# A change to a kernel

A Trainium2 kernel in Tile. Each change is traced through the code before it is run; then its result is given, and at the end why.

## The inputs

From the reference program:

~~~python
D_MODEL = 1024
BATCH = 1
SEQ = 1024
DEPTH = 2
DEC_BATCH = 8
DEC_SEQ = 8
PAST_LEN = 512
PAGE_SIZE = 128
N_META = 16
N_A_LAYERS = DEPTH // 2
N_B_LAYERS = DEPTH - N_A_LAYERS
H_A = 8
DK_A = D_MODEL // (2 * H_A)
DV_A = D_MODEL // H_A
CHUNK_A = 64
GATE_CAP = 15.0
H_B = 16
DH_B = D_MODEL // H_B
Q_BLOCK = 128
D_FF = -(-8 * D_MODEL // (3 * 256)) * 256
EPS = 1e-6
kernel_name = 'fox_mlstm_yoco_step'
_drawn_inputs = setup_inputs
def setup_inputs(seed: int = 0) -> dict:
    key = jax.random.key(seed)
    ks = jax.random.split(key, 32)
    f32 = jnp.float32
    n_pages = PAST_LEN // PAGE_SIZE
    n_phys = (DEC_BATCH * n_pages * 5) // 4
    HK, HV, HD = H_A * DK_A, H_A * DV_A, H_B * DH_B
    def nrm(k, shape, scale=1.0):
        return jax.random.normal(k, shape, f32) * scale
    def gain(k, shape):
        return 1.0 + 0.05 * jax.random.normal(k, shape, f32)
    page_table = jax.random.permutation(ks[8], n_phys)[:DEC_BATCH * n_pages].reshape(DEC_BATCH, n_pages).astype(jnp.int32)
    return {
        'x_prompt': nrm(ks[0], (BATCH, SEQ, D_MODEL)),
        'x_sample': nrm(ks[1], (DEC_BATCH, DEC_SEQ, D_MODEL)),
        'state_C': nrm(ks[2], (N_A_LAYERS, DEC_BATCH, H_A, DK_A, DV_A), 0.5),
        'state_n': nrm(ks[3], (N_A_LAYERS, DEC_BATCH, H_A, DK_A), 0.5),
        'state_m': nrm(ks[4], (N_A_LAYERS, DEC_BATCH, H_A)),
        'cache_k': nrm(ks[5], (n_phys, PAGE_SIZE, H_B, DH_B)),
        'cache_v': nrm(ks[6], (n_phys, PAGE_SIZE, H_B, DH_B)),
        'cache_logf': jax.nn.log_sigmoid(3.0 + nrm(ks[7], (n_phys, PAGE_SIZE, H_B))),
        'page_table': page_table,
        'meta_tokens': nrm(ks[9], (N_META, D_MODEL)),
        'norm_a': gain(ks[10], (N_A_LAYERS, D_MODEL)),
        'w_in_a': nrm(ks[11], (N_A_LAYERS, D_MODEL, 2 * HK + 2 * HV + 2 * H_A), D_MODEL ** -0.5),
        'b_ig_a': nrm(ks[12], (N_A_LAYERS, H_A), 0.5),
        'b_fg_a': 3.0 + nrm(ks[13], (N_A_LAYERS, H_A), 0.5),
        'mh_norm_a': gain(ks[14], (N_A_LAYERS, H_A, DV_A)),
        'w_out_a': nrm(ks[15], (N_A_LAYERS, HV, D_MODEL), HV ** -0.5),
        'norm_kv': gain(ks[16], (D_MODEL,)),
        'w_kvf': nrm(ks[17], (D_MODEL, 2 * HD + H_B), D_MODEL ** -0.5),
        'b_fg_b': 3.0 + nrm(ks[18], (H_B,), 0.5),
        'k_norm_b': gain(ks[19], (DH_B,)),
        'norm_b': gain(ks[20], (N_B_LAYERS, D_MODEL)),
        'w_qo_b': nrm(ks[21], (N_B_LAYERS, D_MODEL, HD + D_MODEL), D_MODEL ** -0.5),
        'q_norm_b': gain(ks[22], (N_B_LAYERS, DH_B)),
        'w_out_b': nrm(ks[23], (N_B_LAYERS, HD, D_MODEL), HD ** -0.5),
        'norm_ffn': gain(ks[24], (DEPTH, D_MODEL)),
        'w_gate_up': nrm(ks[25], (DEPTH, D_MODEL, 2 * D_FF), D_MODEL ** -0.5),
        'w_down': nrm(ks[26], (DEPTH, D_FF, D_MODEL), D_FF ** -0.5),
        'norm_final': gain(ks[27], (D_MODEL,)),
    }
def setup_inputs(seed=0):
    import zlib
    import numpy as np
    out = dict(_drawn_inputs(seed))
    spreads = {}
    factors = {'cache_logf': 2.945, 'norm_b': 8.0, 'q_norm_b': 8.0}
    for name, (base, spread) in spreads.items():
        noise = np.random.default_rng([zlib.crc32(name.encode()), seed]).standard_normal(out[name].shape)
        drawn = base * np.exp(spread * noise) if base else spread * noise
        out[name] = __import__('jax').numpy.asarray(drawn.astype(out[name].dtype))
    for name, factor in factors.items():
        out[name] = (out[name] * factor).astype(out[name].dtype)
    return out
~~~

## The kernel

This version passes the check below. Parts that the changes do not touch are left out, as marked.

~~~python
from contextlib import ExitStack
import concourse.bass as bass
import concourse.tile as tile
from concourse import mybir
from concourse.masks import make_identity
F32 = mybir.dt.float32
F32R = mybir.dt.float32r
I32 = mybir.dt.int32
AF = mybir.ActivationFunctionType
ALU = mybir.AluOpType
AX = mybir.AxisListType
PSUM = bass.MemoryType.PSUM
DRAM = bass.MemoryType.DRAM
P = 128
D = 1024
KT = D // P
NB, NQ = 8, 8
NS = NB * NQ
NM = 16
SEQ = 1024
T0 = NS + NM
T = T0 + SEQ
NP = NM + SEQ
TT = [(0, T0)] + [(T0 + P * i, T0 + P * (i + 1)) for i in range(SEQ // P)]
NT = len(TT)
GRP = [(0, 1, 2), (3, 4, 5), (6, 7, 8)]
TS = [(TT[g[0]][0], TT[g[-1]][1]) for g in GRP]
SL = max(b - a for a, b in TS)
HA, DK, DV = 8, 64, 128
HB, DH = 16, 64
DFF = 2816
NF = DFF // P
PAGE, NPG = 128, 4
PAST = PAGE * NPG
EPS = 1e-6
CAP = 15.0
# ... lines 37 to 42 stand in the diff
        self.n = 0
    def pool(self, name, bufs=1, **kw):
        if kw.get("space") is not DRAM:
            kw.setdefault("reuse_waits", "tile")
        return self.tc.tile_pool(name=name, bufs=bufs, **kw)
    def uid(self, s):
        self.n += 1
        return f"{s}_{self.n}"
    def mm3(self, ps, sh, sl, mh, ml, first, last):
        mm = self.nc.tensor.matmul
        mm(ps, sh, mh, start=first, stop=False)
        mm(ps, sh, ml, start=False, stop=False)
        mm(ps, sl, mh, start=False, stop=last)
    def consts(self):
        nc, I = self.nc, self.I
        c = self.ctx.enter_context(self.pool("const"))
        self.dram = self.ctx.enter_context(self.tc.tile_pool(name="scr", bufs=1, space=DRAM))
# ... lines 60 to 62 left out
        self.ones = c.tile([P, P], F32, name="ones")
        nc.vector.memset(self.ones, 1.0)
        self.eps = c.tile([P, 1], F32, name="eps")
        nc.vector.memset(self.eps, EPS)
        self.gain = c.tile([P, NG], F32, name="gain")
# ... lines 68 to 84 left out
    def load_w(self, pieces, g=None, nk=KT, keep=None):
        nc = self.nc
        n = sum(p.shape[1] for p in pieces)
        new = lambda pool, nm, dt, bufs: pool.tile([P, max(nk * n, self.wmin)], dt, name=self.uid(nm), tag=nm, bufs=bufs)[
            :, : nk * n].rearrange("p (k n) -> p k n", k=nk)
        if self.slots:
            x = self.slot
            cut = lambda t: t[:, : nk * n].rearrange("p (k n) -> p k n", k=nk)
            raw = cut(self.slots[x % 2])
            self.slot += 1
        else:
            raw = new(self.wp, "wraw", F32, self.wbufs[0])
        if self.slots and not keep:
            hi, lo = (cut(self.slots[y]) for y in (2 + x % 4, 6 + x % 4))
        else:
            pool, bufs = (keep, 1) if keep else (self.wp, self.wbufs[1])
            hi, lo = (new(pool, nm, F32R, bufs) for nm in ("whi", "wlo"))
        o = 0
        for p in pieces:
            w = p.shape[1]
            nc.sync.dma_start(raw[:, :, o : o + w], p.rearrange("(k p) n -> p k n", p=P))
            o += w
        if g is None:
            self.split(raw, hi, lo)
        else:
            for k in range(nk):
                gk = self.gain[:, g + k : g + k + 1]
                nc.scalar.activation(hi[:, k], raw[:, k], AF.Copy, scale=gk)
                nc.vector.scalar_tensor_tensor(out=lo[:, k], in0=raw[:, k], scalar=gk, in1=hi[:, k].bitcast(F32),
                                               op0=ALU.mult, op1=ALU.subtract)
        return hi, lo
    def split(self, src, hi, lo):
        self.nc.scalar.copy(hi, src)
        self.nc.vector.tensor_tensor(out=lo, in0=src, in1=hi.bitcast(F32), op=ALU.subtract)
# ... lines 119 to 134 left out
    def new_x(self, t):
        n = TS[t][1] - TS[t][0]
        self.X[t] = tuple(
            self.xp.tile([P, KT, n], F32R, name=self.uid(f"x{t}{s}"), tag=f"x{t}{s}") for s in "hl"
        )
        return self.X[t]
    def x_tile(self, i, k):
# ... lines 142 to 144 left out
        xh, xl = self.X[t]
        return xh[:, k, a:b], xl[:, k, a:b]
    def fm_cols(self, ps, wh, wl, t):
        xh, xl = self.X[t]
        for k in range(KT):
            self.mm3(ps, wh[:, k, :], wl[:, k, :], xh[:, k, :], xl[:, k, :], k == 0, k == KT - 1)
    def tm_proj(self, pieces, g, pp, tag, bufs, evac, then=None):
# ... lines 152 to 156 left out
        for i, (t0, t1) in enumerate(TT):
            m = t1 - t0
            ps = pp.tile([P, 512], F32, name=self.uid("tmps"), tag=tag, bufs=bufs)
            for k in range(KT):
                wh, wl = halves[k // 4]
                xh, xl = self.x_tile(i, k)
                self.mm3(ps[:m, :n], xh, xl, wh[:, k % 4, :], wl[:, k % 4, :], k == 0, k == KT - 1)
# ... lines 164 to 166 left out
    def add_sq(self, H, t, m, sp, x):
        nc = self.nc
        t0, t1 = TS[t]
        n = t1 - t0
        if x == 0:
            self.sums[t] = sp.tile([P, SL], F32, name=self.uid("ns"), tag="ns", bufs=2)
            nc.scalar.activation(self.sums[t][:, :n], H[t][:, m], AF.Square)
            return
        sq = sp.tile([P, SL], F32, name=self.uid("nq"), tag="nq", bufs=2)[:, :n]
# ... lines 176 to 182 stand in the diff
        ps = pp.tile([P, 512], F32, name=self.uid("nps"), tag="n")
        nc.tensor.matmul(ps[:, :n], self.ones, self.sums[t][:, :n], start=True, stop=True)
        r = sp.tile([P, SL], F32, name=self.uid("nr"), tag="nr")[:, :n]
        nc.scalar.activation(r, ps[:, :n], AF.Sqrt, scale=1.0 / D, bias=self.eps)
        for i in GRP[t]:
            yield
# ... lines 189 to 197 stand in the diff
                for k in range(2):
                    nc.vector.scalar_tensor_tensor(
                        out=y[:, k], in0=H[t][:, 2 * z + k], scalar=self.gain[:, g + 2 * z + k : g + 2 * z + k + 1],
                        in1=r, op0=ALU.mult, op1=ALU.mult)
            nc.scalar.copy(xh[:, ks, :], y)
            yield
            nc.vector.tensor_tensor(out=xl[:, ks, :], in0=y, in1=xh[:, ks, :].bitcast(F32), op=ALU.subtract)
    def run(self):
        nc, tc, I, O, ctx = self.nc, self.tc, self.I, self.O, self.ctx
        self.consts()
        self.hD = self.dram.tile([P, KT, T], F32, name="hD")
        self.X = {}
        self.wmin = 0
        self.slots = None
        cy, cb = ExitStack(), ExitStack()
        with ExitStack() as c1:
            self.xp = c1.enter_context(self.pool("x"))
            with ExitStack() as c2:
                vp = c2.enter_context(self.pool("vH"))
                vt = [vp.tile([P, 3 * HA * (DV + 1)], F32, name=f"vA{t}") for t in range(3)]
                heads = self.phase_a(vt)
                H = [v[:, : KT * (t1 - t0)].rearrange("p (k n) -> p k n", k=KT) for v, (t0, t1) in zip(vt, TS)]
                self.mlp(H, I["w_out_a"][0], 0, heads, cb)
            ys = cy.enter_context(self.pool("yS")).tile([P, KT, T0], F32, name="yS")
            self.phase_b(ys, cy.enter_context(self.pool("wg7")), cb)
            self.attend_prompt(ys)
            cy.close()
            hp = c1.enter_context(self.pool("H"))
            H = [hp.tile([P, KT, t1 - t0], F32, name=f"Ht{t}") for t, (t0, t1) in enumerate(TS)]
            self.mlp(H, I["w_out_b"][0], 1)
# ... lines 228 to 235 stand in the diff
            wp = cw.enter_context(self.pool(self.uid("slots"), side="right"))
            self.slot = 0
# ... lines 238 to 243 stand in the diff
                load = lambda e, t: e.dma_start(H[t], self.hD[:, :, TS[t][0] : TS[t][1]])
                ws = []
                for m in range(KT):
                    cut = lambda a: a[:, : KT * P].rearrange("p (k n) -> p k n", k=KT)
                    if cb:
                        raw = wp.tile([P, KT, P], F32, name=self.uid("woraw"), tag="raw", bufs=1) if m < 4 else cut(slots[m % 2])
                    else:
                        raw = cut(slots[1 - m % 2])
                    nc.sync.dma_start(raw, w[:, m * P : (m + 1) * P].rearrange("(k p) n -> p k n", p=P))
                    if (m < 4) == bool(cb):
                        both = wp.tile([P, 2, KT, P], F32R, name=self.uid("wo2"), tag="both", bufs=4)
                        ws.append((both[:, 0], both[:, 1]))
                    else:
                        ws.append((cut(slots[2 + m % 4]), cut(slots[6 + m % 4])))
                    self.split(raw, *ws[m])
                    t = m // 3
                    if m in (1, 4, 7) and (t == 0 or not heads):
                        load(nc.gpsimd if heads else nc.sync, t)
                def unit(t, m, x):
                    n = TS[t][1] - TS[t][0]
                    ps = pp.tile([P, 512], F32, name=self.uid("pops"), tag="po")
# ... lines 265 to 271 stand in the diff
                    for x in range(3):
                        unit(0, x, x)
                        for _ in range(2):
                            gate(1)
                    while gate(1):
                        pass
                    load(nc.gpsimd, 1)
                    H2 = [2]
                    for t, m in ((0, 3), (1, 0), (1, 1), (0, 4), (1, 2), (0, 5), (1, 3), (0, 6), (1, 4), (0, 7), (1, 5),
                                 (1, 6), (1, 7)):
                        unit(t, m, m)
                        if not gate(2) and H2:
                            load(nc.gpsimd, H2.pop())
                    run = (x for t in range(2) for x in norm(t))
                else:
                    for m in range(KT):
                        unit(0, m, m)
                    run = norm(0)
                    for m in range(KT):
                        unit(1, m, m)
                        next(run, None)
# ... lines 293 to 318 stand in the diff
        return f
    return deco
@_add(Net)
def load_x(self):
    nc, I = self.nc, self.I
    with self.pool("lx", bufs=2) as lp, self.pool("lxp", bufs=2, space=PSUM) as pp:
        gr = lp.tile([P, D], F32, name="gr", bufs=1)
        nc.scalar.dma_start(gr, I["norm_a"][0].partition_broadcast(P))
        for i, (t0, t1) in enumerate(TT):
            n = t1 - t0
            if i % 3 == 0:
                self.new_x(i // 3)
            xin = lp.tile([P, D], F32, name="xin", bufs=3)
# ... lines 332 to 336 left out
            xn = lp.tile([P, D], F32, name="xn")
# ... lines 338 to 344 left out
            for g in range(2):
                ks = slice(4 * g, 4 * g + 4)
# ... lines 347 to 351 left out
                xh, xl = self.X[i // 3]
# ... lines 353 to 361 left out
    nc, I, O = self.nc, self.I, self.O
# ... lines 363 to 373 left out
        self.fin = (tm, den, ssq)
# ... lines 375 to 392 left out
        pp = c3.enter_context(self.pool("ppA", bufs=2, space=PSUM))
# ... lines 394 to 432 left out
        def heads(gp, pp, tag="gh", op=None):
# ... lines 434 to 454 left out
    nc, I = self.nc, self.I
# ... lines 456 to 468 left out
        on = sp.tile([P, PAST], F32, name="cso")
        ps = pp.tile([P, 512], F32, name="csps")
        for n in range(NPG):
            nc.tensor.transpose(ps[:, n * P : n * P + P], lp[:, n].rearrange("p b h -> p (b h)"), self.ident)
        nc.scalar.activation(lt, ps, AF.Copy, scale=-1.0)
# ... lines 474 to 480 left out
    nc, I, O = self.nc, self.I, self.O
    tm, den, ssq = self.fin
    if True:
        bias = kp.tile([P, 16], F32, name="gbias")
# ... lines 485 to 593 left out
    nc, I, O = self.nc, self.I, self.O
# ... lines 595 to 597 left out
        for _ in range(n):
            next(fill, None)
    C = [kp.tile([P, 4, DV + 1], F32, name=f"C{a}") for a in range(3)]
    E = mybir.EngineType
# ... lines 602 to 606 left out
        load = lambda i: self.chunk_load(i, sets[i % 3], *args)
# ... lines 608 to 663 left out
    ps = pp.tile([P, P], F32, name="nnp", tag="cps")
# ... lines 665 to 671 left out
def chunk_load(self, i, rp, pp, kp, C, v, qkD, eD, wD, tm, eb=None):
    nc = self.nc
    t0, t1 = TT[i]
# ... lines 675 to 685 left out
    return dict(qk=qk, eb=eb, qw=qw, kw=kw)
@_add(Net)
def first_load(self, R, sp):
    nc, I = self.nc, self.I
# ... lines 690 to 703 left out
    ps = pp.tile([P, 512], F32, name="n0p", tag="sps")
# ... lines 705 to 753 left out
        ps = pp.tile([P, 2, DV + 1], F32, name=f"cp{i}{z}", tag="cps")
# ... lines 755 to 766 left out
def chunk_out(self, i, R, rp, pp, kp, C, v, qkD, eD, wD, tm, den, ssq, f, sp=None, exp=None):
# ... lines 768 to 770 left out
    at, qw = R["eb"], R["qw"]
    W = 96
    nps = []
    def done(ps, g, hs):
        hx = slice(hs[0], hs[0] + 3, 2)
        nc.vector.tensor_copy(den[:L, i, hx], ps[:L, :, DV])
        if i == 0:
            y = R["y"][g]
            nc.scalar.copy(y[:L], ps[:L, :, :DV])
            nps.append((y, hx))
        else:
            nc.scalar.copy(v(i)[:L, hx, :DV], ps[:L, :, :DV])
    new = lambda g: pp.tile([P, 2, DV + 1], F32, name=f"nps{i}{g}", tag="nps")
# ... lines 784 to 856 left out
    ps = pp.tile([P, P], F32, name="nnp", tag="cps")
# ... lines 858 to 864 left out
def norm_heads(self, t, v, rp):
# ... lines 866 to 875 left out
    nc.scalar.activation(f, f, AF.Sqrt, scale=1.0 / DV, bias=self.eps)
    yield
    nc.vector.reciprocal(f, f)
    nc.vector.tensor_tensor(out=f, in0=f, in1=rd, op=ALU.mult)
    for x, i in enumerate(GRP[t]):
        L = TT[i][1] - TT[i][0]
        nc.vector.tensor_tensor(
            out=v(i)[:L, :, :DV], in0=v(i)[:L, :, :DV], in1=f[:L, x, :].unsqueeze(2).broadcast_to([L, HA, DV]),
            op=ALU.mult)
        yield
@_add(Net)
def gate_head(self, t, h, v, og, gp, pp, tag):
    nc = self.nc
    yh, yl = self.X[t] if h else self.new_x(t)
    g0, g1 = TS[t]
    n = g1 - g0
    ps = pp.tile([P, 512], F32, name=self.uid("ghps"), tag=tag)
    for i in GRP[t]:
        t0, t1 = TT[i]
        nc.tensor.transpose(ps[:, t0 - g0 : t1 - g0], v(i)[: t1 - t0, h, :DV], self.ident[: t1 - t0, : t1 - t0])
    y = gp.tile([P, SL], F32, name=self.uid("yg"), tag="yg", bufs=3)
    nc.vector.scalar_tensor_tensor(out=y[:, :n], in0=ps[:, :n], scalar=self.gain[:, G_MH + h : G_MH + h + 1],
# ... lines 898 to 974 stand in the diff
    self.nc.scalar.dma_start(g, self.I["norm_final"].partition_broadcast(P))
    return g
@_add(Net)
def final(self, H, t, gr, sp, pools):
    nc, O = self.nc, self.O
    pp, pn = pools
    s0 = TS[t][0]
    ss = pn.tile([P, 512], F32, name=self.uid("fss"), tag="n")
    r = sp.tile([P, 3], F32, name=self.uid("fr"), tag="fr", bufs=2)
    nc.vector.memset(r, 1.0)
    tiles = [(x, i, TT[i][0], TT[i][1]) for x, i in enumerate(GRP[t])]
    turned = []
# ... lines 987 to 994 stand in the diff
            if (x, g) == (0, 1):
                for y, _, a, b in tiles:
                    nc.tensor.matmul(ss[: b - a, y : y + 1], self.sums[t][:, a - s0 : b - s0], self.ones[:, 0:1],
                                     start=True, stop=True)
                    nc.scalar.activation(r[: b - a, y : y + 1], ss[: b - a, y : y + 1], AF.Sqrt, scale=1.0 / D,
                                         bias=self.eps[: b - a])
                nc.vector.reciprocal(r, r)
            if x == 0 and g == 0:
                continue
            for xx, gg in (((0, 0), (0, 1)) if x == 0 else ((x, g),)):
# ... lines 1005 to 1017 stand in the diff
    self.value_scratch()
# ... lines 1019 to 1028 stand in the diff
                self.mm3(ps[:m, :256], xh, xl, wh[:, k % 4, :], wl[:, k % 4, :], k == 0, k == KT - 1)
            nc.scalar.copy(vs[:m, x], ps[:m, :256])
            for _ in norm:
                pass
        self.value_rows(vs, 3 * t, slice(0, 256))
@_add(Net)
def value_scratch(self):
    scr = lambda n, s: self.dram.tile(s, F32, name=n)
    self.vD = scr("vD", [NP, D])
    self.vsD = scr("vsD", [NS, D])
@_add(Net)
def value_rows(self, t, i0, cs):
    O = self.O
    n = t.shape[1]
    flat = lambda a: a.rearrange("t h d -> t (h d)")
    for po, so in ((flat(O["p_v"][0]), flat(O["s_v"].rearrange("b t h d -> (b t) h d"))), (self.vD, self.vsD)):
# ... lines 1045 to 1051 left out
def phase_b(self, ys, w7, cb):
    nc, I, O = self.nc, self.I, self.O
# ... lines 1054 to 1062 left out
    with self.pool("fb", bufs=2) as fp, self.pool("fbp", bufs=2, space=PSUM) as pp:
# ... lines 1064 to 1076 left out
        flat = lambda a: a.rearrange("t h d -> t (h d)")
# ... lines 1078 to 1096 left out
                raw = fp.tile([P, NT, 256], F32, name=self.uid("raw"), tag="raw")
                nc.gpsimd.memset(raw[NS:, 0, :], 0.0)
                ss = fp.tile([P, NT, 4], F32, name=self.uid("ss"), tag="ss")
# ... lines 1100 to 1146 left out
        w0 = gate(0)
        n = TS[0][1]
        ps = pp.tile([P, 512], F32, name="og0ps", tag="b", bufs=4)
# ... lines 1150 to 1174 left out
        with self.tc.manual_schedule(engines={mybir.EngineType.PE}):
# ... lines 1176 to 1179 left out
    self.slots = None
@_add(Net)
def forget(self, lf):
    nc, I, O = self.nc, self.I, self.O
# ... lines 1184 to 1200 left out
        on = fp.tile([HB, NP], F32, name="onB")
# ... lines 1202 to 1205 left out
        ps = pp.tile([P, 8, HB], F32, name="fgcq", tag="fg")
# ... lines 1207 to 1210 left out
def softmax_rows(self, pool, s, n, mx, cq, tag, bufs=3, divide=True):
# ... lines 1212 to 1223 left out
    nc, I, O = self.nc, self.I, self.O
# ... lines 1225 to 1228 left out
    on = sp.tile([P, NQ], F32, name="cson")
# ... lines 1230 to 1290 left out
    nc, I, O = self.nc, self.I, self.O
# ... lines 1292 to 1301 left out
        for _ in range(n):
            next(fill, None)
    def load(b):
        if b:
            self.load_page(sk, b)
        nck = s2.tile([P, PAST], F32, name=f"nck{b}", tag="nck")
        (nc.sync if b else nc.scalar).dma_start(nck, self.csE[b])
        vp = []
        for n in range(NPG):
            p = s2.tile([P, D], F32, name=f"vp{b}{n}", tag="vp", bufs=6)
            nc.sync.dma_start(p, I["cache_v"][bass.DynSlice(self.pages[b * NPG + n], 1)].rearrange(
                "a p h d -> (a p) (h d)"))
            vp.append(p)
        Q = qb[b % 2]
        for z in range(2):
            r = slice(z * 64, z * 64 + 64)
            for u in range(2):
                c = (2 * u + z) * NQ
                nc.vector.tensor_copy(Q[r, u::2, c : c + NQ], qt[r, u::2, b * NQ : (b + 1) * NQ])
        rows[b] = dict(kp=self.page.pop(b), vp=vp, nck=nck, Q=Q)
# ... lines 1322 to 1332 left out
            R["ps"] = pp.tile([P, PAST], F32, name=f"sps{b}", tag="s", bufs=1)
        for u in range(2):
            for c in range(4):
                nc.tensor.matmul(R["ps"][32 * c : 32 * c + 32, n * PAGE : (n + 1) * PAGE], R["Q"][:, 2 * c + u, :],
                                 R["kT", n][:, 2 * c + u, :], start=(u == 0), stop=(u == 1))
# ... lines 1338 to 1340 left out
        pn = R["pn"] = pp.tile([P, 512], F32, name=f"spn{b}", tag="sn", bufs=1)
# ... lines 1342 to 1346 left out
        nc.vector.tensor_tensor_reduce(out=s[:, :PAST], in0=R["ps"], in1=R["nck"], scale=1.0, scalar=NEG, op0=ALU.add,
                                       op1=ALU.max, accum_out=mx[:, 0:1])
# ... lines 1349 to 1353 left out
        s, pn = R["s"], R["pn"]
        pt = R["pt"] = s2.tile([P, 5, P], F32, name=f"ptS{b}", tag="ptS", bufs=1)
        ps = pp.tile([P, 4, P], F32, name=f"ptp{b}", tag="kt")
# ... lines 1357 to 1361 left out
    def product(b):
        R = rows[b]
        pt = R["pt"]
        po = R["po"] = pp.tile([P, 512], F32, name=f"po{b}", tag="po", bufs=1)
        for n in range(NPG + 1):
            for c in range(4):
                src, m = (R["vp"][n], P) if n < NPG else (vn, NS)
                nc.tensor.matmul(po[32 * c : 32 * c + 32, :256], pt[:m, n, 32 * c : 32 * c + 32],
                                 src[:, 256 * c : 256 * c + 256], start=(n == 0), stop=(n == NPG))
        od = s2.tile([P, 4, DH], F32, name=f"od{b}", tag="od", bufs=1)
        nc.vector.scalar_tensor_tensor(out=od, in0=po[:, :256].rearrange("p (x d) -> p x d", x=4), scalar=R["r"],
                                       in1=dm, op0=ALU.mult, op1=ALU.mult)
        o1 = R["o1"] = s2.tile([P, DH], F32, name=f"o1{b}", tag="o1", bufs=1)
        nc.vector.tensor_reduce(out=o1, in_=od.rearrange("p x d -> p d x"), op=ALU.add, axis=AX.X)
# ... lines 1376 to 1429 left out
        nm = sp.tile([P, NM], F32, name=f"nm{g}")
# ... lines 1431 to 1442 left out
        pn = pp.tile([P, 512], F32, name=f"mps{g}", tag="sn", bufs=1)
# ... lines 1444 to 1462 left out
    for _ in fill:
# ... lines 1464 to 1500 left out
        def place_k(hp, nm=None):
# ... lines 1502 to 1528 left out
        first, firstc, firsts = {}, {}, {}
# ... lines 1530 to 1532 left out
        first[1], firstc[1] = place_k(1), place_c(1)
# ... lines 1534 to 1541 left out
        first[0] = [place_k(0, "qh")]
# ... lines 1543 to 1577 left out
                    ps = [pp.tile([P, 512], F32, name=f"sp{hp}_{qb}_{c}_{z}", tag="sp", bufs=3) for z in range(2)]
# ... lines 1579 to 1693 left out
        E = mybir.EngineType
        with tc.manual_schedule(engines={E.PE, E.DVE, E.Activation, E.Pool}):
# ... lines 1696 to 1759 left out
    arrays, I, O = {}, {}, {}
# ... lines 1761 to 1763 left out
        I[name] = nc.dram_tensor(f"in_{name}", a.shape, _mybir.dt.from_np(a.dtype), kind="ExternalInput").ap()
# ... lines 1765 to 1770 left out
~~~

## The check

Each version is built for the chip and then run in the instruction-level simulator with its race detector on. The run must end, and the outputs must be finite and agree with the reference within bounds. A version can fail by a data race, a semaphore race, a deadlock, NaN or inf, wrong values, a read of memory that it has not written, or a refusal by the build. The simulator fills memory that was never written with NaN and refuses most reads of bytes that still belong to an earlier tile. Tile gives a tile its slot at its first write; tiles of one tag take their slots in the order in which the code first writes them, while other ready work may be reordered; a deadlock over slots is found when the kernel is built.

## Change 1, to the kernel above

~~~diff
--- before.py
+++ after.py
@@ -37,6 +37,82 @@
 NEG = -1.0e30
 G_A, G_F, G_KV, G_B, G_FIN, G_MH = 0, 8, 24, 32, 40, 48
 NG = 56
+class PairWeights:
+    def __init__(self, net, w, slots, H):
+        self.net, self.w = net, w
+        cut = lambda t, a=0: t[:, a : a + KT * P].rearrange("p (k n) -> p k n", k=KT)
+        flat = [h.rearrange("p k n -> p (k n)") for h in H]
+        self.raw = [(cut(slots[0]), cut(slots[1])), (cut(flat[0]), cut(flat[0], KT * P)),
+                    (cut(flat[2], 4 * SL), cut(flat[1], 2 * KT * P))]
+        self.both = [(cut(slots[2 + i]), cut(slots[6 + i])) for i in range(4)]
+    def load(self, x):
+        c0 = x % 2 * DFF + x // 2 * 2 * P
+        for i, r in enumerate(self.raw[x % 3]):
+            self.net.nc.sync.dma_start(r, self.w[:, c0 + i * P : c0 + i * P + P].rearrange("(k p) n -> p k n", p=P))
+    def split(self, x, i, to=None):
+        self.net.split(self.raw[x % 3][i], *(to or self.both[i]))
+    def sums(self, x, to=None):
+        r = self.raw[x % 3]
+        (a11, a12), (a21, a22) = ((y[:, :4], y[:, 4:]) for y in r)
+        (s2, s4), (s3, s1) = ((y[:, :4], y[:, 4:]) for y in to or r)
+        tt = self.net.nc.gpsimd.tensor_tensor
+        tt(out=s1, in0=a21, in1=a22, op=ALU.add)
+        tt(out=s3, in0=a11, in1=a21, op=ALU.subtract)
+        tt(out=s2, in0=s1, in1=a11, op=ALU.subtract)
+        tt(out=s4, in0=a12, in1=s2, op=ALU.subtract)
+    def split_sums(self, x, i, at=None):
+        self.net.split((at or self.raw[x % 3])[i], *self.both[2 + i])
+    def parts(self, x):
+        return self.both[:2], self.both[2:]
+class TwoNorms:
+    def __init__(self, net, H, g, sp, pp, Tx):
+        self.net, self.y1, self.y2, self.g, self.sp, self.pp, self.T = net, H[1], H[2], g, sp, pp, Tx
+        self.lo, self.hi = slice(0, 4), slice(4, 8)
+    def sub(self, o, a, b):
+        self.net.nc.vector.tensor_tensor(out=o, in0=a, in1=b, op=ALU.subtract)
+    def low(self, o, y, h):
+        self.sub(o, y, h.bitcast(F32))
+    def root(self):
+        net, nc = self.net, self.net.nc
+        ps = self.pp.tile([P, 512], F32, name=net.uid("nps"), tag="n")
+        nc.tensor.matmul(ps[:, :SL], net.ones, net.sums[2], start=True, stop=True)
+        self.r = self.sp.tile([P, SL], F32, name=net.uid("nr"), tag="nr")
+        nc.scalar.activation(self.r, ps[:, :SL], AF.Sqrt, scale=1.0 / D, bias=net.eps)
+    def inverse(self):
+        for x in range(3):
+            self.net.nc.vector.reciprocal(self.r[:, x * P : x * P + P], self.r[:, x * P : x * P + P])
+    def scaled(self):
+        net = self.net
+        self.x = net.new_x(2)
+        for k in range(KT):
+            net.nc.vector.scalar_tensor_tensor(out=self.y2[:, k], in0=self.y2[:, k],
+                                               scalar=net.gain[:, self.g + k : self.g + k + 1], in1=self.r,
+                                               op0=ALU.mult, op1=ALU.mult)
+    def first(self):
+        self.sub(self.y1[:, self.lo], self.y2[:, self.lo], self.y1[:, self.lo])
+        self.net.nc.scalar.copy(self.T[1][0], self.y1[:, self.lo])
+    def second(self):
+        net, nc, lo, hi, y1, y2 = self.net, self.net.nc, self.lo, self.hi, self.y1, self.y2
+        self.t2 = [net.ny(net.uid("t2")) for z in range(2)]
+        self.sub(y2[:, lo], y2[:, hi], y2[:, lo])
+        nc.scalar.copy(self.x[0][:, lo], y2[:, lo])
+        for z, t in enumerate(self.t2):
+            self.sub(t, y2[:, 4 + 2 * z : 6 + 2 * z], y1[:, 2 * z : 2 * z + 2])
+            nc.scalar.copy(self.T[2][0][:, 2 * z : 2 * z + 2], t)
+        self.low(self.x[1][:, lo], y2[:, lo], self.x[0][:, lo])
+        for z, t in enumerate(self.t2):
+            self.low(self.T[2][1][:, 2 * z : 2 * z + 2], t, self.T[2][0][:, 2 * z : 2 * z + 2])
+        nc.scalar.copy(self.x[0][:, hi], y2[:, hi])
+    def third(self):
+        for z, t in enumerate(self.t2):
+            ks = slice(4 + 2 * z, 6 + 2 * z)
+            self.sub(self.y1[:, ks], self.y1[:, ks], t)
+        self.net.nc.scalar.copy(self.T[4][0], self.y1[:, self.hi])
+        self.low(self.T[1][1], self.y1[:, self.lo], self.T[1][0])
+    def fourth(self):
+        self.low(self.T[4][1], self.y1[:, self.hi], self.T[4][0])
+    def fifth(self):
+        self.low(self.x[1][:, self.hi], self.y2[:, self.hi], self.x[0][:, self.hi])
 class Net:
     def __init__(self, ctx, tc, I, O):
         self.ctx, self.tc, self.nc, self.I, self.O = ctx, tc, tc.nc, I, O
@@ -176,7 +252,7 @@
         nc.scalar.activation(sq, H[t][:, m], AF.Square)
         s = self.sums[t][:, :n]
         (nc.vector if x == KT - 1 else nc.gpsimd).tensor_tensor(out=s, in0=s, in1=sq, op=ALU.add)
-    def norm_x(self, H, t, g, sp, pp):
+    def norm_x(self, H, t, g, sp, pp, inplace=False, psum=False):
         nc = self.nc
         t0, t1 = TS[t]
         n = t1 - t0
@@ -189,9 +265,15 @@
             rs = r[:, TT[i][0] - t0 : TT[i][1] - t0]
             nc.vector.reciprocal(rs, rs)
         xh, xl = self.new_x(t)
-        for z in range(4):
+        for k in range(KT if psum else 0):
+            y = pp.tile([P, 512], F32, name=self.uid("npy"), tag="n")[:, :n]
+            nc.vector.tensor_tensor(out=y, in0=H[t][:, k], in1=r, op=ALU.mult)
+            nc.scalar.copy(xh[:, k], y)
+            yield
+            nc.vector.tensor_tensor(out=xl[:, k], in0=y, in1=xh[:, k].bitcast(F32), op=ALU.subtract)
+        for z in range(0 if psum else 4):
             ks = slice(2 * z, 2 * z + 2)
-            y = sp.tile([P, 2, SL], F32, name=self.uid("ny"), tag="ny", bufs=3)[:, :, :n]
+            y = H[t][:, ks] if inplace else self.ny(self.uid("ny"))[:, :, :n]
             if g is None:
                 nc.vector.tensor_tensor(out=y, in0=H[t][:, ks], in1=r.unsqueeze(1).broadcast_to([P, 2, n]), op=ALU.mult)
             else:
@@ -228,8 +310,9 @@
     def mlp(self, H, w, l, heads=None, cb=None):
         nc = self.nc
         self.sums = {}
-        with self.pool(self.uid("nsp")) as sp, self.pool(self.uid("npp"), bufs=2, space=PSUM) as pn, \
-                self.tc.manual_schedule(engines={mybir.EngineType.PE}):
+        with self.pool(self.uid("nsp")) as sp, self.pool(self.uid("npp"), bufs=2, space=PSUM) as pn:
+            self.ny = lambda nm: sp.tile([P, 2, SL], F32, name=nm, tag="ny", bufs=3)
+            self.nq = lambda nm: sp.tile([P, SL], F32, name=nm, tag="nq", bufs=2)
             if cb:
                 self.wmin = 4 * 272
             cw = cb or ExitStack()
@@ -238,6 +321,7 @@
             slots = {x: wp.tile([P, max(self.wmin, KT * P)], F32 if x < 2 else F32R, name=self.uid("slot"))
                      for x in (range(10) if cb else (*range(2, 10), 0, 1))}
             with ExitStack() as c:
+                c.enter_context(self.tc.manual_schedule(engines={mybir.EngineType.PE}))
                 gp = c.enter_context(self.pool(self.uid("gh")))
                 wp = c.enter_context(self.pool(self.uid("wo")))
                 pp = c.enter_context(self.pool(self.uid("po"), bufs=3, space=PSUM))
@@ -265,7 +349,11 @@
                     self.fm_cols(ps[:, :n], *ws[m], t)
                     nc.vector.tensor_tensor(out=H[t][:, m], in0=H[t][:, m], in1=ps[:, :n], op=ALU.add)
                     self.add_sq(H, t, m, sp, x)
-                norm = lambda t: self.norm_x(H, t, G_F + 8 * l, sp, pn)
+                    if t == 2:
+                        nc.gpsimd.dma_start(self.hD[:, m, TS[t][0] : TS[t][1]], H[t][:, m])
+                    elif x == KT - 1:
+                        nc.gpsimd.dma_start(self.hD[:, :, TS[t][0] : TS[t][1]], H[t])
+                norm = lambda t: self.norm_x(H, t, G_F + 8 * l, sp, pn, inplace=t == 1)
                 if heads:
                     gate = heads(gp, c.enter_context(self.pool("ghp", bufs=2, space=PSUM)), "gh",
                                  lambda n: sp.tile([P, 2, SL], F32, name=n, tag="ny", bufs=3)[:, 0])
@@ -293,26 +381,37 @@
                     for _ in run:
                         pass
                     run = norm(1)
-                first = []
+                weights = PairWeights(self, self.I["w_gate_up"][l], slots, H)
                 for x, m in enumerate((4, 5, 6, 7, 0, 1, 2, 3) if cb else range(KT)):
                     unit(2, m, x)
                     for _ in range(2):
                         next(run, None)
-                    if x in (3, 5):
-                        self.slots = slots
-                        first.append(self.load_w([self.I["w_gate_up"][l][:, (x == 5) * DFF : (x == 5) * DFF + P]]))
+                    if x == 3:
+                        weights.load(0)
+                    elif x == 4:
+                        weights.load(1)
+                    elif x == 5:
+                        weights.split(0, 0)
+                        weights.split(0, 1)
+                        weights.sums(0)
+                    elif x == 6:
+                        weights.split_sums(0, 0)
+                        weights.split_sums(0, 1)
                 for _ in run:
                     pass
+                weights.sums(1, weights.raw[0])
+                self.slots = slots
             with cw if not cb else ExitStack():
                 each = lambda t, m: self.add_sq(H, t, m, sp, m)
+                norm2 = lambda Tx: TwoNorms(self, H, G_F + 8 * l, sp, pn, Tx)
                 if cb:
                     def after(t):
                         nc.gpsimd.dma_start(self.hD[:, :, TS[t][0] : TS[t][1]], H[t])
-                        return self.norm_x(H, t, None, sp, pn)
-                    self.ffn(H, l, first, norm(2), each, after, self.first_values)
+                        return self.norm_x(H, t, None, sp, pn, psum=t < 2)
+                    self.ffn(H, l, weights, norm2, each, after, self.first_values)
                 else:
                     fin = self.final_setup(sp)
-                    self.ffn(H, l, first, norm(2), each, None, lambda fp, pp, last: self.final(H, last, fin, sp, (pp, pn)))
+                    self.ffn(H, l, weights, norm2, each, None, lambda fp, pp, last: self.final(H, last, fin, sp, (pp, pn)))
 def _add(cls):
     def deco(f):
         setattr(cls, f.__name__, f)
@@ -898,77 +997,253 @@
                                    in1=og[:, :n], op0=ALU.mult, op1=ALU.mult)
     self.split(y[:, :n], yh[:, h, :], yl[:, h, :])
 @_add(Net)
-def ffn(self, H, l, first, begin, each, after, end):
+def ffn(self, H, l, weights, norm, each, after, end):
     nc, I = self.nc, self.I
-    wg, wd = I["w_gate_up"][l], I["w_down"][l]
-    CH = 2
-    with self.pool(f"ffn{l}", bufs=2) as fp, self.pool(f"ffnp{l}", bufs=3, space=PSUM) as pp:
-        acts = {}
-        def gate_up(f):
-            ah = fp.tile([P, T], F32R, name=f"ah{l}_{f}", tag="ah", bufs=4)
-            al = fp.tile([P, T], F32R, name=f"al{l}_{f}", tag="al", bufs=4)
-            ss = {}
-            w = dict(enumerate(first)) if f == 0 else {}
-            order = [(u, t) for u in range(2) for t in range(3)]
-            if f == 0:
-                order = [(0, 0), (0, 1), (1, 0), (1, 1), (0, 2), (1, 2)]
-            for x, (u, t) in enumerate(order):
-                for _ in range(3 if f == 0 and x in (1, 2) else 99 if f == 0 and x == 3 else 0):
-                    next(begin, None)
-                if u not in w:
-                    c0 = u * DFF + f * P
-                    w[u] = self.load_w([wg[:, c0 : c0 + P]])
-                t0, t1 = TS[t]
-                n = t1 - t0
-                ps = pp.tile([P, 512], F32, name=self.uid("fps"), tag="f")
-                self.fm_cols(ps[:, :n], *w[u], t)
-                if u == 0:
-                    s = fp.tile([P, SL], F32, name=self.uid("fs"), tag="fs", bufs=4)
-                    nc.scalar.activation(s[:, :n], ps[:, :n], AF.Silu)
-                    ss[t] = s
+    E = mybir.EngineType
+    fixed = lambda *e: self.tc.manual_schedule(engines={E.PE, *e})
+    wd = I["w_down"][l]
+    size = [b - a for a, b in TS]
+    flat = [h.rearrange("p k n -> p (k n)") for h in H]
+    hT = [self.dram.tile([P, NF, n], F32, name=f"hT{l}_{t}") for t, n in enumerate(size)]
+    with self.pool(f"ffn{l}") as fp, self.pool(f"ffnp{l}", space=PSUM) as pp:
+        Tx = {x: tuple(fp.tile([P, 4, SL], F32R, name=f"T{l}_{x}{s}") for s in "hl") for x in (2, 1, 4)}
+        fs0 = fp.tile([P, 3 * SL], F32, name=f"fs{l}")
+        fs = [fs0[:, x * SL : x * SL + SL] for x in range(3)]
+        fs += [flat[0][:, 2048 : 2048 + SL]] + [flat[2][:, a : a + SL] for a in (0, SL, 2 * SL, 3 * SL, 2560)]
+        fs += [flat[1][:, a * SL : a * SL + SL] for a in range(5)]
+        turn = [0]
+        def place():
+            turn[0] += 1
+            return fs[(turn[0] - 1) % len(fs)]
+        bank = lambda nm, tag: pp.tile([P, 512], F32, name=self.uid(nm), tag=tag, bufs=2 if tag == "f" else 4)
+        tt = nc.vector.tensor_tensor
+        add = lambda o, i, j: tt(out=o, in0=i, in1=j, op=ALU.add)
+        half = lambda w, z: tuple(y[:, 4 * z : 4 * z + 4] for y in w)
+        keep = {}
+        class Unit:
+            def __init__(u, x, a=None):
+                u.odd, u.f = x % 2, x // 2 * 2
+                b, u.s = weights.parts(x)
+                u.a = a or b
+                u.ps, u.c = {}, None
+            def product(u, b, w, x, first, tag="d"):
+                if first:
+                    u.ps[b] = bank(f"m{b}", "d")[:, :SL]
+                for k in range(4):
+                    for i, (p, q) in enumerate(((0, 0), (0, 1), (1, 0))):
+                        nc.tensor.matmul(u.ps[b], w[p][:, k], x[q][:, k], start=first and k == i == 0,
+                                         stop=k == 3 and i == 2, skip_group_check=True)
+            def done(u, t, i, o, src):
+                n = size[t]
+                if u.odd:
+                    tt(out=o[:, :n], in0=src[:, :n], in1=keep[t, i][:, :n], op=ALU.mult)
+                    nc.sync.dma_start(hT[t][:, u.f + i], o[:, :n])
                 else:
-                    s = ss[t]
-                    nc.vector.tensor_tensor(out=s[:, :n], in0=ps[:, :n], in1=s[:, :n], op=ALU.mult)
-                    self.split(s[:, :n], ah[:, t0:t1], al[:, t0:t1])
-            acts[f] = (ah, al)
-        def down(c0, c1):
-            last = c1 - c0 > 1
-            hv = [[self.load_w([wd[c * CH * P : (c + 1) * CH * P, z * 512 : z * 512 + 512]], nk=CH)
-                   for c in range(c0, c1)] for z in range(2)]
-            nk = CH * (c1 - c0)
-            steps = iter(())
-            for z0 in ((None,) if last else (0, 1)):
-                for t, (t0, t1) in enumerate(TS):
-                    for m in (range(8) if last else range(4 * z0, 4 * z0 + 4)):
-                        ms = slice((m % 4) * P, (m % 4) * P + P)
-                        ps = pp.tile([P, 512], F32, name=self.uid("dps"), tag="d")
-                        o = ps[:, : t1 - t0]
-                        for k in range(nk):
-                            wh, wl = hv[m // 4][k // CH]
-                            ah, al = acts[c0 * CH + k]
-                            self.mm3(o, wh[:, k % CH, ms], wl[:, k % CH, ms], ah[:, t0:t1], al[:, t0:t1], k == 0,
-                                     k == nk - 1)
-                        nc.vector.tensor_tensor(out=H[t][:, m], in0=H[t][:, m], in1=o, op=ALU.add)
-                        if last:
-                            each(t, m)
-                            next(steps, None)
-                            if after is None and t and m == 1:
-                                end(fp, pp, t - 1)
-                    if last and after is None:
-                        if t == 2:
-                            end(fp, pp, t)
-                    elif last:
-                        for _ in steps:
-                            pass
-                        steps = after(t)
-            if last and after:
-                end(fp, pp, steps)
-        NC = NF // CH
-        for f in range(NF):
-            gate_up(f)
-            if f >= CH and f % CH == 0 and f // CH < NC - 1:
-                down(f // CH - 1, f // CH)
-        down(NC - 2, NC)
+                    nc.scalar.activation(o[:, :n], src[:, :n], AF.Silu)
+                    keep[t, i] = o
+            def own(u, t, i):
+                return keep[t, i] if u.odd else place()
+            def w(u, i, ks=range(KT)):
+                if 0 in ks:
+                    u.ps["w", i] = bank("fps", "f")
+                ps = u.ps["w", i][:, : size[0]]
+                xh, xl = self.X[0]
+                for k in ks:
+                    self.mm3(ps, u.a[i][0][:, k], u.a[i][1][:, k], xh[:, k], xl[:, k], k == 0, k == KT - 1)
+            def w_out(u, i):
+                u.done(0, i, u.own(0, i), u.ps["w", i])
+            def m1(u):
+                u.product(1, half(u.a[0], 0), half(self.X[1], 0), True)
+            def m1_out(u, o=None):
+                u.c = place() if o is None else o
+                nc.scalar.copy(u.c, u.ps[1])
+            def m2(u):
+                u.product(1, half(u.a[0], 1), half(self.X[1], 1), False)
+            def m2_out(u):
+                u.done(1, 0, u.own(1, 0), u.ps[1])
+            def m6(u):
+                u.product(2, half(u.s[0], 0), Tx[2], True)
+            def m6_out(u):
+                add(u.c, u.c, u.ps[2])
+            def m7(u):
+                u.product(3, half(u.s[1], 0), half(self.X[2], 0), True)
+            def m7_out(u):
+                u.v = place()
+                add(u.v, u.c, u.ps[3])
+            def m5(u):
+                u.product(4, half(u.s[1], 1), Tx[1], True)
+            def m5_out(u):
+                add(u.v, u.v, u.ps[4])
+                u.done(2, 1, u.v, u.v)
+            def m4(u):
+                u.product(3, half(u.a[1], 1), Tx[4], False)
+            def m4_out(u):
+                o = place()
+                add(o, u.c, u.ps[3])
+                u.done(1, 1, o, o)
+            def m3(u):
+                u.product(4, half(u.s[0], 1), half(self.X[2], 1), False)
+            def m3_out(u):
+                add(u.c, u.c, u.ps[4])
+                u.done(2, 0, u.c, u.c)
+            def do(u, *names):
+                for n in names:
+                    i = [int(n[1])] if n[0] == "w" else []
+                    n = "w" if i else n
+                    getattr(u, n)(*i)
+                    getattr(u, n + "_out")(*i)
+        cut = lambda ts, n: [tuple(y.rearrange("p k n -> p (k n)")[:, i * 2 * SL : i * 2 * SL + 2 * SL] for y in ts)
+                             for i in range(n)]
+        NC = NF // 2
+        seq = [(t, z, c) for t in range(3) for z in range(2)
+               for c in ((*range(1, NC), 0) if (t, z) == (2, 1) else range(NC))]
+        hseq = [i for i, (t, z, c) in enumerate(seq) if z == 0 or (t, c) == (2, 0)]
+        hraw, hpart, wraw, wpart = {}, {}, {}, {}
+        def h_load(j):
+            if j < len(hseq):
+                t, z, c = seq[hseq[j]]
+                n = size[t]
+                hraw[j] = self.ny(f"hr{l}_{j}").rearrange("p k n -> p (k n)")[:, : 2 * n].rearrange("p (k n) -> p k n", k=2)
+                nc.gpsimd.dma_start(hraw[j], hT[t][:, 2 * c : 2 * c + 2])
+        def h_split(j):
+            if j < len(hseq):
+                t, z, c = seq[hseq[j]]
+                x0, x1, x2 = (cut(self.X[y], n) for y, n in ((0, 3), (1, 4), (2, 4)))
+                a = [y for x in (2, 1, 4) for y in cut(Tx[x], 2)] + x2
+                y = a[2] if z else [x0 + x1 + a[:4], a[4:] + x1 + a[:1], a[1:] + a[:1] + a[1:2]][t][c]
+                hpart[t, c] = tuple(p[:, : 2 * size[t]].rearrange("p (k n) -> p k n", k=2) for p in y)
+                self.split(hraw.pop(j), *hpart[t, c])
+        view = lambda y: y[:, : KT * P].rearrange("p (k n) -> p k n", k=2)
+        def w_load(i):
+            if i < len(seq):
+                t, z, c = seq[i]
+                wraw[i] = view((self.slots[0], self.slots[1], fs0)[i % 3])
+                nc.sync.dma_start(wraw[i], wd[2 * c * P : 2 * c * P + 2 * P, 512 * z : 512 * z + 512].rearrange(
+                    "(k p) n -> p k n", p=P))
+        def w_split(i):
+            if i < len(seq):
+                wpart[i] = tuple(view(self.slots[y + i % 4]) for y in (2, 6))
+                self.split(wraw.pop(i), *wpart[i])
+        with fixed(E.DVE, E.Activation):
+            n = norm(Tx)
+            a1 = tuple(y.rearrange("p k n -> p (k n)")[:, : KT * P].rearrange("p (k n) -> p k n", k=KT) for y in Tx[4])
+            weights.split(1, 0, a1)
+            g, u = Unit(0), Unit(1, [a1, weights.parts(1)[0][1]])
+            g.w(0, range(5))
+            n.root()
+            g.w(0, range(5, KT))
+            g.w_out(0)
+            g.do("m1")
+            n.inverse()
+            g.do("w1")
+            n.scaled()
+            g.do("m2")
+            n.first()
+            u.m1()
+            u.m1_out(self.nq(f"c{l}"))
+            n.second()
+            u.w(0)
+            u.m2()
+            n.third()
+            g.m7()
+            g.m6()
+            n.fourth()
+            g.m6_out()
+            g.m7_out()
+            g.do("m5")
+            n.fifth()
+            weights.load(2)
+            g.do("m4")
+            weights.split(1, 1)
+            weights.split_sums(1, 1, weights.raw[0])
+            g.do("m3")
+            u.w_out(0)
+            u.m2_out()
+            weights.split_sums(1, 0, weights.raw[0])
+            u.do("w1", "m6")
+            weights.split(2, 0)
+            u.do("m7", "m5", "m4")
+            weights.split(2, 1)
+            weights.sums(2)
+            weights.load(3)
+            u.do("m3")
+            weights.split_sums(2, 0)
+            weights.split_sums(2, 1)
+        with fixed():
+            for x in range(2, NF - 1):
+                if x + 2 < NF:
+                    weights.load(x + 2)
+                u = Unit(x)
+                u.do("w0", "w1", "m1", "m6", "m2")
+                weights.split(x + 1, 0)
+                u.do("m7", "m5", "m4")
+                weights.split(x + 1, 1)
+                weights.sums(x + 1)
+                if x == NF - 2:
+                    for j in range(3):
+                        h_load(j)
+                u.do("m3")
+                weights.split_sums(x + 1, 0)
+                weights.split_sums(x + 1, 1)
+        with fixed(E.DVE, E.Activation):
+            u = Unit(NF - 1)
+            w_load(0)
+            w_load(1)
+            u.do("w0", "w1", "m1")
+            h_split(0)
+            h_split(1)
+            u.do("m6", "m2")
+            w_split(0)
+            h_load(3)
+            h_load(4)
+            u.do("m7", "m5", "m4")
+            w_split(1)
+            u.do("m3")
+            for i in range(2, 5):
+                w_load(i)
+            steps, acc, pend, hj = iter(()), {}, [], 2
+            def ends(t):
+                nonlocal steps
+                steps = after(t) if after else end(fp, pp, t)
+            for i, (t, z, c) in enumerate(seq):
+                n = size[t]
+                lead, last = i % NC == 0, i % NC == NC - 1
+                wh, wl = wpart.pop(i)
+                ah, al = hpart[t, c]
+                for m in range(4):
+                    if lead:
+                        acc[m] = bank("dps", "d")
+                    o = acc[m][:, :n]
+                    ms = slice(m * P, m * P + P)
+                    for k in range(2):
+                        self.mm3(o, wh[:, k, ms], wl[:, k, ms], ah[:, k], al[:, k], lead and k == 0, last and k == 1)
+                    if last:
+                        add(H[t][:, 4 * z + m], H[t][:, 4 * z + m], o)
+                        pend.append(lambda t=t, m=4 * z + m: each(t, m))
+                        if i == len(seq) - 1:
+                            while pend:
+                                pend.pop(0)()
+                if last and z and t < 2:
+                    pend.append(lambda t=t: ends(t))
+                w_split(i + 2)
+                if i + 2 in hseq:
+                    h_split(hj)
+                    h_load(hj + 3)
+                    hj += 1
+                w_load(i + 5)
+                if i in (2, 16, 38):
+                    y = (2, 16, 38).index(i)
+                    nc.gpsimd.dma_start(H[y], self.hD[:, :, TS[y][0] : TS[y][1]])
+                next(steps, None)
+                if not last:
+                    for _ in range(2):
+                        if pend:
+                            pend.pop(0)()
+            if after:
+                end(fp, pp, after(2))
+            else:
+                for _ in end(fp, pp, 2):
+                    pass
 @_add(Net)
 def final_setup(self, sp):
     g = sp.tile([P, D], F32, name="gfin")
@@ -987,8 +1262,8 @@
     for x, i, t0, t1 in tiles:
         L = t1 - t0
         for g in range(2):
-            ps = (pn.tile([P, 512], F32, name=self.uid("fin"), tag="n") if (x, g) == (1, 1) else
-                  pp.tile([P, 512], F32, name=self.uid("fin"), tag="f"))
+            d = t == 2 and x
+            ps = pp.tile([P, 512], F32, name=self.uid("fin"), tag="d" if d else "f", bufs=4 if d else 2)
             for k in range(4):
                 nc.tensor.transpose(ps[:L, k * P : k * P + P], H[t][:, 4 * g + k, t0 - s0 : t1 - s0], self.ident)
             turned.append(ps)
@@ -1005,13 +1280,14 @@
                 _, ii, a, b = tiles[xx]
                 L = b - a
                 gs = slice(gg * 512, gg * 512 + 512)
-                o = sp.tile([P, 2, SL], F32, name=self.uid("ny"), tag="ny", bufs=3).rearrange("p k t -> p (k t)")[:, :512]
+                o = self.ny(self.uid("ny")).rearrange("p k t -> p (k t)")[:, :512]
                 nc.vector.scalar_tensor_tensor(out=o[:L], in0=turned[2 * xx + gg][:L], scalar=r[:L, xx : xx + 1],
                                                in1=gr[:L, gs], op0=ALU.mult, op1=ALU.mult)
                 if ii == 0:
                     nc.sync.dma_start(O["y_sample"].rearrange("b t d -> (b t) d")[:, gs], o[:NS])
                 else:
                     nc.sync.dma_start(O["y_prompt"][0, (ii - 1) * P : ii * P, gs], o)
+        yield
 @_add(Net)
 def first_values(self, fp, pp, norm):
     nc = self.nc
@@ -1019,10 +1295,10 @@
     w = self.I["w_kvf"]
     halves = [self.load_w([w[z * 512 : (z + 1) * 512, D : D + 256]], G_KV + 4 * z, nk=4) for z in range(2)]
     for t in range(3):
-        vs = fp.tile([P, T], F32, name=f"vf{t}", tag="ah", bufs=4)[:, :768].rearrange("p (i d) -> p i d", i=3)
+        vs = self.ny(f"vf{t}").rearrange("p k t -> p (k t)").rearrange("p (i d) -> p i d", i=3)
         for x, i in enumerate(GRP[t]):
             m = TT[i][1] - TT[i][0]
-            ps = pp.tile([P, 512], F32, name=self.uid("tmps"), tag="f")
+            ps = pp.tile([P, 512], F32, name=self.uid("tmps"), tag="f", bufs=2)
             for k in range(KT):
                 wh, wl = halves[k // 4]
                 xh, xl = self.x_tile(i, k)
~~~

### Trace

1. Hunks, in order.
- `PairWeights`: loads two 128-column weight blocks, splits them, forms sums. Touches slots 0-9 and bytes of H.
- `TwoNorms`: norm of group 2 plus the operand differences. Touches H[1], H[2], X[2], `Tx`, tags `ny`, `n`, `nr`.
- `norm_x`: `inplace` writes H; `psum` puts y into tag `n`.
- `mlp`: `self.ny` (3 bufs), `self.nq` (2 bufs); PE manual order moved to the inner block; H stored to `hD`; weights loaded in the group-2 loop.
- `ffn`: a seven-product scheme, DRAM `hT`, tags `f` (2) and `d` (4), then a down phase with manual order on PE, DVE and Activation.
- `final`: becomes a generator, takes PSUM from `f` or `d`, takes its output tile from `self.ny`.
- `first_values`: takes `vs` from `self.ny`, PSUM from `f`.

2. Algebra. `sums` gives s1=a21+a22, s3=a11-a21, s2=s1-a11, s4=a12-s2, each written over a source no longer needed: s1 over a22, s3 over a21, s2 over a11, s4 over a12. `TwoNorms` gives T1=b12-b11, T2=b22-T1, X[2] low=b22-b12, and `third` forms b21-T2, the negative of the usual T4. `m4_out` adds, which matches that sign. Bank 3 holds M7 then M7+M4, bank 4 holds M5 then M5+M3, and each intermediate value is read before the second product. The four outputs come out as Winograd's form requires.

3. Byte layout in H. Sizes are 336, 384, 384, so the flat widths are 2688, 3072, 3072. `raw[1]` is flat[0] 0-2048 and the fourth `fs` is 2048-2432. `raw[2]` is flat[2] 1536-2560 and flat[1] 2048-3072. The other `fs` are flat[2] 0-1536 and 2560-2944, and flat[1] 0-1920. They are disjoint and in bounds.

4. Is H[0] overwritten too soon by `weights.load(1)` at x=4? Ten `next(run)` calls have passed. `norm(0)` yields 3+4=7 times and ends in the eighth call, and H[0] was stored to `hD` at its last unit. Closed for the phase-0 path; in the other path `norm(0)` is drained before group 2 starts.

5. `place()` at start: the first four results use `fs` 0-3. The fifth, in `g.m7_out`, is flat[2] 0-384, the low half of y2, whose last read is the `low` in `second`. `n.fifth` reads only the high half, and `weights.load(2)` follows it. A pair of units takes 6+3=9 of 14 places, so the kept gate values survive until the odd unit multiplies by them.

6. Weight parts. In the loop, `both[0]` is rewritten after w0, m1, m2; `both[1]` after w1 and m4; the sums after m3. At the start, `a1` lives in Tx[4]; its readers u.m1, u.w0, u.m2 precede `n.third`, which writes Tx[4][0]. Unit 21 uses raw[0], and `w_load(0)` into slot 0 follows `split_sums(21, ...)`. Closed by order in the code.

7. PSUM. `n` 2 + `f` 2 + `d` 4 = 8 banks, the whole of the 8 that the Trainium skill's PSUM page gives. Slots of `d` at the start: g1, u1, g3, g2, then g4 takes g1's slot after `g.do("m2")`; u2 takes g2's slot, free since `g.m6_out`. Neither waits on something later. New PSUM operands are read by DVE or ACT, at most one per DVE instruction, as that page demands; the `sums` on GpSimd touch SBUF only.

8. Space in the ffn pool: `Tx` 6 x 1536 x 4 = 36864 B plus fs0 4608 B = 41472 B. Before: 8 x 1104 x 4 = 35328 plus 4 x 1536 = 6144, also 41472 B. No growth.

9. Slots of tag `ny` in the down phase. `self.ny` has `bufs=3`. `h_load(j)` takes one slot by a DMA, and it is freed after `self.split(hraw.pop(j), ...)`, which is an ACT copy and a DVE subtract. `h_load(0..2)` run at x=20; splits 0 and 1 are followed by loads 3 and 4, leaving hraw 2, 3, 4. In the loop each step does `h_split(hj)` then `h_load(hj + 3)`, leaving hj+1, hj+2, hj+3. So all three slots are held whenever `next(steps, None)` is reached, until the loads run out.

10. hseq is i = 0-10, 22-32, 44-54 and 65, so 34 entries. At i=8 split 10 and load 13 occur; 11, 12, 13 stay held through i=19. At i=20 split 11, load 14. At i=25 (27 is in hseq) split 16, load 19; held are 17, 18, 19, all below 34.

11. Does anything else ask for `ny` there? In layer 0 `after` gives `norm_x(..., psum=t < 2)`, whose y is in tag `n`, so no `ny` is taken. `first_values` takes `ny` only after the loop, when every hraw has been split. Layer 0 closes.

12. Layer 1 has `after` None, so `steps = end(fp, pp, t)` is `self.final(...)`. At i=21 four `each` entries and one `ends` are appended. i=22 and i=23 pop two each, i=24 pops `ends(0)`. At i=25 `next(steps, None)` starts `final`. Before its first `yield`, at (x, g) = (0, 1), it runs `o = self.ny(...)` and writes o with `nc.vector.scalar_tensor_tensor`. That is a fourth live `ny` tile beside hraw 17, 18, 19.

13. Could a hraw slot come free first? hraw 17 is freed only by `h_split(17)` at i=26. Its second reader is `self.nc.vector.tensor_tensor` in `split`, on DVE, written after the o instruction. The whole loop is inside `with fixed(E.DVE, E.Activation)`, so DVE keeps code order and cannot move that subtract ahead of o. Could the hraw loads take their slots after o instead? Tiles of one tag are first written in code order, and loads 17-19 are written before o. The o write waits for the release of hraw 17, which waits for a DVE instruction behind o. This is a cycle.

14. Is the cycle dependent on timing? No. The slot count, tag order and DVE order are all fixed. The second output of `final` would ask for a fifth slot, and `ends(1)` would meet the same state near i=47.

15. Remaining places. `final` itself uses `f` in pairs and consumes both before the next; `d` is used only for t=2, after the accumulators are read. `h_split` targets use X[0] and X[1] only after their gate products. No earlier fault appears in the printed lines.

16. Weighing: the arithmetic, bytes and banks close. The one fault is the `ny` slot taken by `final` in layer 1 while three prefetched hraw tiles hold every slot under a fixed DVE order. It is certain on every schedule and is met when the kernel is built. Forecast: a deadlock over slots.

Verdict before the run: it deadlocks (chance of passing: 6 in 100).

### Result

The version deadlocked.

~~~text
DeadlockException: Deadlock detected!
Tile ny_1309_28103 (needed by I-28104, InstTensorScalarPtr from kernel.py::1284) is waiting for a slot of tag 'ny' of pool 'nsp_1067' (bufs=3); all of that tag's slots are held by hr1_17_28012, hr1_18_28049, hr1_19_28080.
Tile fin_1311_28140 (needed by I-28141, InstMatmult from kernel.py::1268) is waiting for a slot of tag 'f' of pool 'ffnp1' (bufs=2); all of that tag's slots are held by fin_1307_28086, fin_1308_28091.
If the tiles on a line above must be live at the same time, raise bufs= for their tag or give some of them another tag.
  line 2043, in kernel: with tile.TileContext(nc) as tc:
~~~

## Trying a fix

Step 13 found this: I-28104 is the first write of ny_1309, kept out by hr1_17, hr1_18 and hr1_19. The second line follows: fin_1311 awaits reads of fin_1307 and fin_1308. A repair can leave one slot; prefetching one tile less needs no bytes.

~~~diff
--- before.py
+++ after.py
@@ -1196,5 +1196,4 @@
             w_split(0)
             h_load(3)
-            h_load(4)
             u.do("m7", "m5", "m4")
             w_split(1)
@@ -1229,5 +1228,5 @@
                 if i + 2 in hseq:
                     h_split(hj)
-                    h_load(hj + 3)
+                    h_load(hj + 2)
                     hj += 1
                 w_load(i + 5)
~~~

After the first two splits only hraw 2 and 3 stay; each later split of hj leaves hj+1 and hj+2. The output of `final` takes the third slot, and the next output waits only for a store already written. All 34 loads still occur, and no space is added. The later code of layer 1 was hidden by the deadlock, and no value was compared, so a race or a wrong value is the remaining risk. Chance of passing: 77 in 100.

The patched version passed the check.

The run confirms that two prefetched tiles leave the slot `final` needs; the patched version was not run on a chip. The patch cures the fault for the check. It gives up one prefetched tile of the down phase, in layer 0 too, where `after` takes no `ny` slot in the loop. Raising `bufs` of `ny` to 4, in `mlp`'s two definitions alike, is another place, for 3072 bytes per partition; it was not tried, and the printed lines do not show whether that space is free.

## Why change 1 failed

A tile whose slots are all held waits for a release, and when every such release ends in an instruction behind the waiting write on one fixed engine order, none comes. The rule rests on the code's `with fixed(E.DVE, E.Activation)` and on the message. Before the change `final` also took its output from tag `ny`, but no `hraw` tiles stood in that tag and only PE was fixed.

On a chip. The build stops while the instructions are being ordered, so no program exists and nothing reaches a chip.

The trace in hindsight. The forecast was right. Steps 12 and 13 decided it, resting on the slot count of steps 9 and 10.

Step 2 is false for unit 1 in "each written over a source no longer needed": `weights.sums(1, weights.raw[0])` writes its sums into slots 0 and 1, not over its sources. Step 15 is loose in "uses `f` in pairs and consumes both before the next". That holds for x = 0; from x = 1 on, `((x, g),)` consumes each tile singly. Step 14 is false in "would ask for a fifth slot": the store that follows each output frees its slot, and in the patched version the outputs pass with one slot beside two held tiles.

The recount bears out 34 loads, 9 of 14 places, 8 banks and 41472 B on both sides. The result settles that the three prefetched tiles are live when `final` starts. Step 14's repeat near i=47 was not reached in the failing build.

To carry over. When a change puts prefetched tiles into a tag that a later routine also uses, count the tiles held where that routine starts, and check whether a fixed engine order puts every instruction that would free one behind the one that needs it.
